# A change to a kernel

A Trainium2 kernel in raw Bass. Each change is traced through the code before it is run; then its result is given, and at the end why.

## The inputs

From the reference program:

~~~python
D_MODEL = 2048
BATCH = 1
SEQ = 256
DEPTH = 1
DEC_BATCH = 8
DEC_SEQ = 8
PAST_LEN = 256
PAGE_SIZE = 128
MIX_WIDTH = D_MODEL
ATTN_WIDTH = MIX_WIDTH // 2
POOL_WIDTH = MIX_WIDTH - ATTN_WIDTH
N_HEADS = 8
HEAD_DIM = ATTN_WIDTH // (2 * N_HEADS)
V_DIM = 2 * HEAD_DIM
ROT_DIM = HEAD_DIM // 4
ROPE_THETA = 500000.0
POOL_WINDOWS = (2, 4, 8, 16)
N_POOL_GROUPS = len(POOL_WINDOWS)
POOL_GROUP_WIDTH = POOL_WIDTH // N_POOL_GROUPS
POOL_HIST = max(POOL_WINDOWS) - 1
IN_WIDTH = 3 * ATTN_WIDTH + POOL_WIDTH
D_FF = 4 * D_MODEL
N_MOD = 6
Q_BLOCK = 128
EPS = 1e-6
kernel_name = "hymba_diffattn_pool_decoder_step"
_drawn_inputs = setup_inputs
def setup_inputs(seed: int = 0) -> dict:
    key = jax.random.key(seed)
    ks = jax.random.split(key, 28)
    n_pages = PAST_LEN // PAGE_SIZE
    n_used = DEC_BATCH * n_pages
    n_phys = (n_used * 5) // 4
    def nrm(k, shape, s):
        return jax.random.normal(k, shape, jnp.float32) * s
    def gain(k, shape):
        return 1.0 + 0.05 * jax.random.normal(k, shape, jnp.float32)
    page_table = jax.random.permutation(ks[7], n_phys)[:n_used].reshape(DEC_BATCH, n_pages).astype(jnp.int32)
    return {
        "x_prompt": nrm(ks[0], (BATCH, SEQ, D_MODEL), 1.0),
        "x_sample": nrm(ks[1], (DEC_BATCH, DEC_SEQ, D_MODEL), 1.0),
        "cache_k": nrm(ks[2], (DEPTH, n_phys, PAGE_SIZE, N_HEADS, 2 * HEAD_DIM), 1.0),
        "cache_v": nrm(ks[3], (DEPTH, n_phys, PAGE_SIZE, N_HEADS, V_DIM), 1.0),
        "state_pool": nrm(ks[4], (DEPTH, DEC_BATCH, POOL_HIST, POOL_WIDTH), 1.0),
        "page_table": page_table,
        "c_prompt": nrm(ks[5], (BATCH, D_MODEL), 1.0),
        "c_sample": nrm(ks[6], (DEC_BATCH, D_MODEL), 1.0),
        "w_ada": nrm(ks[8], (DEPTH, D_MODEL, N_MOD * D_MODEL), 0.5 * D_MODEL ** -0.5),
        "b_ada": nrm(ks[9], (DEPTH, N_MOD * D_MODEL), 0.01),
        "g_pre_mix": gain(ks[10], (DEPTH, D_MODEL)),
        "w_in": nrm(ks[11], (DEPTH, D_MODEL, IN_WIDTH), D_MODEL ** -0.5),
        "lambda_q1": nrm(ks[12], (DEPTH, HEAD_DIM), 0.1),
        "lambda_k1": nrm(ks[13], (DEPTH, HEAD_DIM), 0.1),
        "lambda_q2": nrm(ks[14], (DEPTH, HEAD_DIM), 0.1),
        "lambda_k2": nrm(ks[15], (DEPTH, HEAD_DIM), 0.1),
        "g_subln": gain(ks[16], (DEPTH, V_DIM)),
        "w_pool": nrm(ks[17], (DEPTH, N_POOL_GROUPS, POOL_GROUP_WIDTH, POOL_GROUP_WIDTH), POOL_GROUP_WIDTH ** -0.5),
        "pool_scale": gain(ks[18], (DEPTH, POOL_WIDTH)),
        "w_out": nrm(ks[19], (DEPTH, MIX_WIDTH, D_MODEL), MIX_WIDTH ** -0.5),
        "g_post_mix": gain(ks[20], (DEPTH, D_MODEL)),
        "g_pre_ffn": gain(ks[21], (DEPTH, D_MODEL)),
        "w_ff1": nrm(ks[22], (DEPTH, D_MODEL, D_FF), D_MODEL ** -0.5),
        "w_ff2": nrm(ks[23], (DEPTH, D_FF, D_MODEL), D_FF ** -0.5),
        "g_post_ffn": gain(ks[24], (DEPTH, D_MODEL)),
    }
def setup_inputs(seed=0):
    import zlib
    import numpy as np
    out = dict(_drawn_inputs(seed))
    spreads = {}
    factors = {'b_ada': 3.722,
     'lambda_q1': 4.184,
     'lambda_q2': 189.112,
     'lambda_k2': 3.123,
     'g_subln': 5.7,
     'pool_scale': 5.326,
     'g_post_mix': 3.906,
     'g_pre_ffn': 3.647,
     'g_post_ffn': 4.078}
    for name, (base, spread) in spreads.items():
        noise = np.random.default_rng([zlib.crc32(name.encode()), seed]).standard_normal(out[name].shape)
        drawn = base * np.exp(spread * noise) if base else spread * noise
        out[name] = __import__('jax').numpy.asarray(drawn.astype(out[name].dtype))
    for name, factor in factors.items():
        out[name] = (out[name] * factor).astype(out[name].dtype)
    return out
~~~

## The kernel

This version passes the check below. Parts that the changes do not touch are left out, as marked.

~~~python
import concourse.bass as bass
from concourse import mybir
import numpy as np
P = 128
D = 2048
KT = D // P
NP_, NS = 256, 64
T = NP_ + NS
SEQS, STEPS = 8, 8
NSEQ = 1 + SEQS
HEADS, HD = 8, 64
PAST, PAGE, PAGES = 256, 128, 2
# ... lines 13 to 17 left out
SCALE = HD ** -0.5
# ... lines 19 to 21 left out
QUARTERS, Q_GROUPS, U_GROUPS, OUT_GROUPS = 4, 2, 2, 4
STREAM = 8 + 12 * QUARTERS + 12 * Q_GROUPS + 8 * (U_GROUPS + OUT_GROUPS) + 36 * GROUPS
DENSE = [2, 5, 8, 11]
# ... lines 25 to 30 stand in the diff
FFN_C4 = OUT_C4 + OUT_GROUPS
BANK_LEAD = 4 * QUARTERS - 2 * Q_C4
U_ORDER = [6, 7, 4, 5, 2, 3, 0, 1]
PIECES = [("dve", 0, 4), ("pool", 11, 14), ("dve", 4, 8), ("pool", 14, KT), ("dve", 8, 11)]
# ... lines 35 to 38 left out
G_PRE_MIX, G_POST_MIX, G_PRE_FFN, G_POST_FFN, G_POOL, G_SUB, G_END = 0, 16, 32, 48, 64, 72, 73
class Steps:
    def __init__(self, eng, sem):
        self.eng, self.sem, self.base, self.n = eng, sem, 0, 0
    def mark(self, instruction):
        instruction.then_inc(self.sem, 1)
        self.n += 1
    def wait(self):
        self.eng.wait_ge(self.sem, self.base + self.n)
    def then(self, instruction):
        self.mark(instruction)
        self.wait()
# ... lines 51 to 56 left out
def decoder_step(nc, stream, x_cm, c_cm, kc, vc, table_pg, state_cm, w_pool, bias, gains, lam4, trig, consts,
# ... lines 58 to 60 left out
    ds = bass.ds
    base = (nc.sbuf_base + 31) // 32 * 32
    cursor = [base]
    def at(name, shape, dtype, offset):
        return nc.alloc_sbuf_tensor_at(name, shape, dtype, offset=offset)
    def region(nbytes):
        start = cursor[0]
        cursor[0] += (nbytes + 31) // 32 * 32
        assert cursor[0] <= nc.sbuf_usable_end, cursor[0]
        return start
    def own(name, shape, dtype=f32):
        return at(name, shape, dtype, region(4 * int(np.prod(shape[1:]))))
    raw = [own(f"raw{s}", [P, 2048]) for s in range(4)]
    w_hi = [own(f"w_hi{q}", [P, 1024], f32r) for q in range(4)]
    w_lo = [own(f"w_lo{q}", [P, 1024], f32r) for q in range(4)]
# ... lines 76 to 81 stand in the diff
    k_pages = at("k_pages", [P, 2, PAGES, HEADS * PAGE], f32, R_C)
    v_pages = at("v_pages", [P, 2, PAGES, HEADS * P], f32, R_C + 16384)
    v_rows = at("v_rows", [P, 2, HEADS * P], f32, R_C + 32768)
    squares = at("squares", [P, KT, T], f32, R_C)
    normed = at("normed", [P, KT, T], f32, R_C + KT * T * 4)
# ... lines 87 to 94 left out
    dprobs_t = at("dprobs_t", [P, 2, PAGES, P], f32, R_XS + 3072)
    R_A = region(KT * T * 4)
# ... lines 97 to 103 stand in the diff
    q_pick = at("q_pick", [P, 2, HEADS, 32], f32, R_S)
    dnew_t = at("dnew_t", [NS, 2, P], f32, R_S + 2048)
# ... lines 106 to 119 stand in the diff
    ones = own("ones", [P, P])
    silu_c = own("silu_c", [P, KT, NSEQ])
    lam_in = own("lam_in", [HD, 4])
    lam_pr = own("lam_pr", [HD, 2])
    small = own("small", [P, 48])
    pages_sb = own("pages_sb", [1, SEQS * PAGES], i32)
    eps = small[:, 0:1]
    lam_e = small[:, 1:3]
    coef4 = small[:, 3:7]
# ... lines 129 to 139 stand in the diff
    slot_used = [S(f"slot_used{s}") for s in range(4)]
    half_free = S("half_free")
    bank_free = [S(f"bank_free{b}") for b in range(4)]
    first_done = S("first_done")
    hi_ready = S("hi_ready")
# ... lines 145 to 149 left out
    squared, meaned, rooted, normed_s, rstd_s = S("squared"), S("meaned"), S("rooted"), S("normed_s"), S("rstd_s")
    ada_copied, sel_done, mod_done = S("ada_copied"), S("sel_done"), S("mod_done")
    gate_done, mod_sum = S("gate_done"), S("mod_sum")
    prompt_mod, sample_mod, h_hi_s, h_ready = S("prompt_mod"), S("sample_mod"), S("h_hi_s"), S("h_ready")
# ... lines 154 to 165 left out
    hist_set, state_loaded, pooled, poolw_loaded, y_done, y_hi, pooled_ready = [S(n) for n in (
        "hist_set", "state_loaded", "pooled", "poolw_loaded", "y_done", "y_hi", "pooled_ready")]
# ... lines 168 to 176 stand in the diff
    def wait_chunk(eng, c4, j):
        eng.wait_ge(half_free, 8 * c4 + (2 * j + 6))
    def quarter_use(g):
        return 2 + 3 * g
    def out_use(n):
        return 2 + 3 * (QUARTERS + Q_GROUPS) + 2 * (U_GROUPS + n)
    def ffn_use(g):
        return out_use(OUT_GROUPS) + 9 * g
# ... lines 185 to 189 left out
    def fill_ada(f):
        c4, use, off, j = fill(f)
# ... lines 192 to 196 left out
    def seq_view(ap):
        return ap.rearrange("p k (q b) -> p k q b", b=SEQS)
    def bcast_seq(ap9):
        k = ap9.shape[1]
        return ap9[:, :, 1:NSEQ].unsqueeze(2).to_broadcast([P, k, STEPS, SEQS])
# ... lines 202 to 211 stand in the diff
                continue
            part = back[:, first:end, :]
            mine.then(eng.tensor_tensor(part, part, rstd[:, :].unsqueeze(1).to_broadcast([P, end - first, T]), ALU.mult))
            eng.tensor_tensor(x[:, first:end, :], x[:, first:end, :], part, ALU.add).then_inc(done, 1)
# ... lines 216 to 218 left out
    def _(sp):
        with sp.Fori(0, STREAM // 4) as i:
            for s in range(4):
                sp.wait_ge(slot_used[s], 2 * i + 2)
                for h in range(2):
                    half = slice(h * 1024, (h + 1) * 1024)
# ... lines 225 to 231 stand in the diff
    def _(act):
        mine = Steps(act, astep)
# ... lines 234 to 236 left out
        for dst, src in ((tab[:, :], consts), (gain[:, :], gains), (ada_bias[:, :, :], bias)):
            act.dma_start(dst, src).then_inc(tables_loaded, 16)
        act.wait_ge(c_loaded, 16)
        act.activation(c_exp[:, :, :], silu_c[:, :, :], ACT.Exp, scale=-1.0).then_inc(c_exped, 1)
# ... lines 241 to 246 left out
        def copy_parts(turn):
            act.wait_ge(parts_summed, turn + 1)
            act.activation(rstd[:, :], bank[5][:, 0:T], ACT.Copy).then_inc(parts_copied, 1)
        def root(src, need_mean, width):
            act.wait_ge(meaned, need_mean)
            act.activation(rstd[:, :], src, ACT.Sqrt, bias=eps, scale=1.0 / width).then_inc(rooted, 1)
        def ada_copy(nb, use, off):
            slot, u = use_of(use, off)
            act.wait_ge(slot_used[slot], 2 * u + 4)
            act.wait_ge(sel_done, nb + 1)
            act.activation(ada_rows[:, :], ADA[:, :], ACT.Copy).then_inc(ada_copied, 1)
        def hi_half(c4, use, off, j, h):
            slot, u = use_of(use, off)
            act.wait_ge(raw_loaded[slot][h], 16 * (u + 1))
            act.wait_ge(half_free, 8 * c4 + (2 * j + h + 1))
            act.activation(w_hi[2 * (j % 2) + h][:, :], raw[slot][:, h * 1024:(h + 1) * 1024], ACT.Copy).then_inc(
                hi_ready, 1)
        def block4(c4, use, offs, following, evac, t, ada_nb=None):
# ... lines 265 to 276 left out
        def freed(ins, j):
            ins.then_inc(bank_free[j % 2], 1)
# ... lines 279 to 404 left out
        def pool_hi(n):
            act.wait_ge(y_done, n + 1)
            tile = U_ORDER[n]
            act.activation(m_hi[:, HEADS + tile, :], Y_BANKS[n % 4][:, 0:T], ACT.Copy,
                           scale=gain[:, G_POOL + tile:G_POOL + tile + 1]).then_inc(y_hi, 1)
        attn_hi(slice(0, 4), slice(0, NP_), 4)
        act.wait_ge(sub_mean, 5)
        act.activation(sub_sq[:, :, NP_:T], bank[3][:, :].rearrange("p (h t) -> p h t", t=NS), ACT.Sqrt, bias=eps).then_inc(
# ... lines 413 to 415 left out
            pool_hi(n)
# ... lines 417 to 461 stand in the diff
                if nxt is not None:
                    for h in range(2):
                        hi_half(*nxt, h)
                if last:
                    act.wait_ge(bank_free[j % 2], 2 * c4 + (BANK_LEAD + j // 2 + 2))
                    act.wait_ge(sq_summed, 4 * t + (j + KT + 1))
                    act.activation(out_sq[j % 2][:, :], back[:, ds(4 * t + j, 1), :].rearrange("p a t -> p (a t)"),
                                   ACT.Square).then_inc(squared, 1)
# ... lines 470 to 476 stand in the diff
                block4(c4 + 1 + t, use + 2 + t, PLAIN, (c4 + 2 + t, use + 3 + t, 0, 0),
# ... lines 478 to 481 left out
        mlp_group(0, first=True)
# ... lines 483 to 489 stand in the diff
        dve.memset(ADA[:, :], 0.0).then_inc(slot_used[0], 2)
        dve.memset(ones[:, :], 1.0 / P).then_inc(ones_set, 1)
        mine.mark(dve.memset(eps, EPS))
        mine.mark(dve.memset(coef4, 1.0))
        for n, (sem, by) in enumerate([(slot_used[1], 2), (slot_used[2], 2), (slot_used[3], 2), (half_free, 4), (bank_free[0], 1),
                                       (bank_free[1], 1), (bank_free[2], 1), (bank_free[3], 1), (ada_copied, 1),
                                       (sel_done, 1), (mod_done, 1), (sq_summed, 2), (hidden, 2)]):
            dve.memset(small[:, 32 + n:33 + n], float(n)).then_inc(sem, by)
# ... lines 498 to 511 left out
        def invert_root(turn):
            dve.wait_ge(rooted, turn + 1)
            dve.reciprocal(rstd[:, :], rstd[:, :]).then_inc(rstd_s, 1)
            dve.wait_ge(rstd_s, turn + 1)
        def times_rstd(dst, src, g):
            return dve.tensor_tensor(dst[:, 4 * g:4 * g + 4, :], src[:, 4 * g:4 * g + 4, :],
                                     rstd[:, :].unsqueeze(1).to_broadcast([P, 4, T]), ALU.mult)
# ... lines 519 to 527 left out
        def lo_half(c4, use, off, j, h):
            slot, u = use_of(use, off)
            dve.wait_ge(hi_ready, 8 * c4 + (2 * j + h + 1))
            q = 2 * (j % 2) + h
            dve.tensor_tensor(w_lo[q][:, :], raw[slot][:, h * 1024:(h + 1) * 1024], w_hi[q][:, :],
                              ALU.subtract).then_inc(slot_used[slot], 1)
        def block4(c4, use, offs, following, evac, t, ada_nb=None):
# ... lines 535 to 544 left out
        def scale_gain(first_block, g0):
            dve.scalar_tensor_tensor(gate[:, :, :], mod_of(first_block), 1.0,
                                     gain[:, g0:g0 + KT].unsqueeze(2).to_broadcast([P, KT, NSEQ]),
                                     ALU.add, ALU.mult).then_inc(gate_done, 1)
# ... lines 549 to 757 left out
        def pool_lo(n):
            dve.wait_ge(y_hi, n + 1)
            tile = U_ORDER[n]
            dve.scalar_tensor_tensor(m_lo[:, HEADS + tile, :], Y_BANKS[n % 4][:, 0:T], gain[:, G_POOL + tile:G_POOL + tile + 1],
                                     m_hi[:, HEADS + tile, :], ALU.mult, ALU.subtract).then_inc(pooled_ready, 1)
# ... lines 763 to 770 left out
            pool_lo(n)
# ... lines 772 to 825 stand in the diff
            mine.then(dve.tensor_tensor(relu2[j % 2][:, :], relu[j % 2][:, :], relu[j % 2][:, :], ALU.mult))
            hi = m_hi[:, ds(n, 1), :].rearrange("p a t -> p (a t)")
            mine.then(dve.tensor_copy(hi, relu2[j % 2][:, :]))
            dve.tensor_tensor(m_lo[:, ds(n, 1), :].rearrange("p a t -> p (a t)"), relu2[j % 2][:, :], hi,
                              ALU.subtract).then_inc(hidden, 1)
        def evac_ff2(c4, j, t):
            n = 4 * t + j
            wait_chunk(dve, c4, j)
            tile = back[:, ds(n, 1), :].rearrange("p a t -> p (a t)")
# ... lines 835 to 841 stand in the diff
            dve.tensor_tensor(seq_view(back[:, tile, NP_:T]), seq_view(back[:, tile, NP_:T]), bcast_seq(gate[:, tile, :]),
                              ALU.mult)
            dve.tensor_tensor(back[:, tile, 0:NP_], back[:, tile, 0:NP_], gate[:, tile, 0:1].to_broadcast([P, 1, NP_]),
                              ALU.mult).then_inc(prompt_gated, 1)
# ... lines 846 to 852 stand in the diff
                mine.enter(t, 8)
# ... lines 854 to 858 left out
            if last:
                evac = evac_last
                dve.wait_ge(mod_done, GATE2 + 5)
# ... lines 862 to 867 left out
        mlp_group(0, first=True)
        outer = Steps(dve, dstep)
        outer.base, outer.n = mine.base, mine.n
        with dve.Fori(0, GROUPS - 2) as turn:
            outer.enter(turn, 32)
            mine.base, mine.n = outer.base, 0
# ... lines 874 to 880 stand in the diff
    def _(pool):
        mine = Steps(pool, pstep)
        pool.dma_start(pages_sb[:, :], table_pg).then_inc(pg_loaded, 16)
        mine.then(pool.memset(k_cm, 0.0))
        pool.memset(small[:, 29:30], 0.0).then_inc(sums_zeroed, 1)
        pool.wait_ge(meaned, 1)
        pool.memset(v_cm[:, :, :], 0.0).then_inc(sums_zeroed, 1)
        def modulate_part(count, gates, g, shift):
            pool.wait_ge(gate_done, gates)
            pool.wait_ge(normed_s, count)
            tiles = slice(4 * g, 4 * g + 4)
# ... lines 892 to 971 left out
        pool_tile(7)
# ... lines 973 to 1011 stand in the diff
            pe.matmul(bank[5][:, 0:T], ones[:, :], sq_sum[:, :], start=True, stop=True).then_inc(meaned, 1)
        def sum_parts(turn):
            pieces = [(4 * g, 4 * g + 4) for g in range(4)] if turn == 0 else [(a, b) for _, a, b in PIECES]
            n = 0
            for piece, (first, end) in enumerate(pieces):
                pe.wait_ge(squared, 4 * turn + piece + 1)
                for k in range(first, end):
                    rows = slice(n % 4 * 32, n % 4 * 32 + 32)
# ... lines 1020 to 1022 left out
        def mean_of_parts(turn):
            pe.wait_ge(parts_copied, turn + 1)
            pe.matmul(bank[5][:, 0:T], ones[:, :], rstd[:, :], start=True, stop=True).then_inc(meaned, 1)
# ... lines 1026 to 1035 left out
        def ada_turn(nb):
            pe.wait_ge(ada_copied, nb + 2)
            pe.wait_ge(mod_done, nb + 1)
            for t in range(4):
                last = pe.transpose(MODT[:, t * P:(t + 1) * P], ada_rows[:, t * P:(t + 1) * P], ident)
            last.then_inc(sel_done, 1)
# ... lines 1042 to 1054 left out
        def super4(sb_c4, use, nb, xh, xl, ready):
            for j in range(4):
                ada_chunk(nb, use, 2 * j, j)
                for h in range(2):
                    product_half(sb_c4, use, SUPER[j], j, h, xh, xl, ready)
            ada_turn(nb)
        def plain4(c4, use, xh, xl, ready):
            for j in range(4):
                for h in range(2):
                    product_half(c4, use, PLAIN[j], j, h, xh, xl, ready)
        pe.wait_ge(ones_set, 1)
        pe.wait_ge(lam_pred, 1)
        pe.matmul(bank[6][:, 0:2], ones[0:HD, :], lam_pr[:, :], start=True, stop=True).then_inc(lam_summed, 1)
# ... lines 1068 to 1073 left out
        pe.wait_ge(tables_loaded, 48)
        ada_turn(0)
# ... lines 1076 to 1087 stand in the diff
        with pe.Fori(0, QUARTERS) as g:
            use = quarter_use(g)
            for j in range(4):
                a = 2 * (j % 2) + 1
                ada_chunk(2 + 2 * g + j // 2, use, DENSE_ADA[j // 2][a], a)
                if j == 0:
                    pe.wait_ge(h_ready, g + 1)
                slot, u = use_of(use, DENSE[j])
# ... lines 1096 to 1114 left out
        def fill_half(f, h):
            c4, use, off, j = fill(f)
            adas, done = fill_ada(f)
# ... lines 1118 to 1124 stand in the diff
            if h == 1 and done is not None:
                ada_turn(done)
        for h in range(2):
            fill_half(0, h)
        for b in range(4):
            pe.wait_ge(bank_free[b], 4 * QUARTERS + 1)
        for t in range(6):
# ... lines 1132 to 1134 left out
            rows = P if tile < 2 else NS
# ... lines 1136 to 1267 left out
        def mix_wait(h, part):
            if part == 0:
# ... lines 1270 to 1294 stand in the diff
        with pe.Fori(1, GROUPS) as g:
            mlp_group(g)
        pe.wait_ge(sq_summed, 2 + 2 * KT)
        mean_of_sum()
    block.__exit__(None, None, None)
def shape_tables():
    tab = np.zeros((P, C_END), np.float32)
    rows = np.arange(P)
# ... lines 1303 to 1327 left out
def weight_stream(w_ada, w_in, w_out, w_ff1, w_ff2):
    def ada_block(nb):
        part, column = ADA_ORDER[nb]
        first = part * D + column * 512
        part = w_ada[:, first:first + 512].reshape(4, 4, P, 512)
# ... lines 1333 to 1340 stand in the diff
        ada = [c for nb in blocks for c in ada_block(nb)]
        out = []
        for n in range(len(products) + len(ada)):
            out.append(products[places.index(n)] if n in places else ada.pop(0))
        return out
    first_q, first_k, first_v, first_u = 0, 8, 16, 24
# ... lines 1347 to 1353 stand in the diff
        chunks += place([chunk(w_in, first_u + U_ORDER[4 * n + j]) for j in range(4)], SUPER, (14 + n,))
    for n in range(OUT_GROUPS):
# ... lines 1356 to 1362 stand in the diff
    return np.ascontiguousarray(rows.reshape(rows.shape[0], -1, P).transpose(2, 1, 0))
# ... lines 1364 to 1405 left out
~~~

## The check

Each version is built for the chip and then run in the instruction-level simulator with its race detector on. The run must end, and the outputs must be finite and agree with the reference within bounds. A version can fail by a data race, a semaphore race, a deadlock, NaN or inf, wrong values, a read of memory that it has not written, or a refusal by the build. The simulator fills memory that was never written with NaN and refuses most reads of bytes that still belong to an earlier tile. The race detector takes semaphore waits and drains, with what follows from them, as order. Queue order serves between TensorE's matmuls and transposes, except in the row-tile case below; on another engine it does not order a compute instruction's write after an earlier compute instruction's read, whatever the distance. It also counts as data races, when nothing orders them, two engines on one PSUM bank and 32-partition quadrant, reads included; two matmuls from different row tiles of one tiling mode into one bank and quadrant; and two Pool instructions in which different Q7 cores both read or both write the same 16 partitions, the cores being counted from each operand's start partition. A wait on an engine's compute instruction covers its earlier compute instructions. Most reads of SBUF or PSUM bytes last written under another tensor's name are refused, padding included.

## Change 1, to the kernel above

~~~diff
--- before.py
+++ after.py
@@ -25,6 +25,9 @@
 DENSE_ADA = [[0, 1, 3, 4], [6, 7, 9, 10]]
 SUPER = [1, 3, 5, 7]
 PLAIN = [0, 1, 2, 3]
+FIRST, FIRST_ADA = [0, 4, 6, 7], [1, 2, 3, 5]
+TOKENS = [0, 128, 192]
+PAIRS = KT // 2
 Q_C4 = QUARTERS
 U_C4 = Q_C4 + Q_GROUPS
 OUT_C4 = U_C4 + U_GROUPS
@@ -76,6 +79,7 @@
     R_H = region(2 * KT * T * 4)
     h_hi, h_lo = at("h_hi", [P, KT, T], f32r, R_H), at("h_lo", [P, KT, T], f32r, R_H + KT * T * 4)
     pool_w = at("pool_w", [P, POOL_GROUPS, 2, 256], f32, R_H)
+    x_scaled, m_scaled = at("x_scaled", [P, KT, T], f32, R_H), at("m_scaled", [P, KT, T], f32, R_H + KT * T * 4)
     R_C = region(2 * KT * T * 4)
     m_hi, m_lo = at("m_hi", [P, KT, T], f32r, R_C), at("m_lo", [P, KT, T], f32r, R_C + KT * T * 4)
     v_cm = at("v_cm", [P, HEADS, T], f32, R_C)
@@ -97,7 +101,9 @@
     back = at("back", [P, KT, T], f32, R_A)
     q_cm, k_cm = back[:, 0:HEADS, :], back[:, HEADS:KT, :]
     sub_sq = k_cm
-    v_new = own("v_new", [NS, HEADS * P])
+    R_V = region(HEADS * P * 4)
+    v_new = at("v_new", [NS, HEADS * P], f32, R_V)
+    gated_sq, x_gated, x_sq = [at(n, [P, T], f32, R_V + i * T * 4) for i, n in enumerate(("gated_sq", "x_gated", "x_sq"))]
     ada_rows = own("ada_rows", [P, 512])
     R_S = region(5120)
     rope = [at(f"rope{n}", [P, T], f32, R_S + n * T * 4) for n in range(4)]
@@ -106,14 +112,19 @@
     d_rows = at("d_rows", [P, 512], f32, R_S + 3072)
     out_sq = [at(f"out_sq{n}", [P, T], f32, R_S + n * T * 4) for n in range(2)]
     sq_sum = at("sq_sum", [P, T], f32, R_S + 2 * T * 4)
+    x_sq_sum = at("x_sq_sum", [P, T], f32, R_S + 3 * T * 4)
+    pair = [at(f"pair{n}", [P, 2, T], f32, R_S + n * 2 * T * 4) for n in range(2)]
     relu = [at(f"relu{n}", [P, T], f32, R_S + n * T * 4) for n in range(2)]
     relu2 = [at(f"relu2{n}", [P, T], f32, R_S + (2 + n) * T * 4) for n in range(2)]
     R_T = region(3 * T * 4)
     cos_sin = at("cos_sin", [P, 2, T], f32, R_T)
     rstd = at("rstd", [P, T], f32, R_T + 2 * T * 4)
+    cross_sum, gated_sum = at("cross_sum", [P, T], f32, R_T), at("gated_sum", [P, T], f32, R_T + T * 4)
+    mixed = at("mixed", [P, 2, T], f32, R_T)
     win = [at(f"win{n}", [P, UP + US], f32, R_T + n * 1824) for n in range(2)]
     mod = own("mod", [P, 24, 4, NSEQ])
     gate = own("gate", [P, KT, NSEQ])
+    scale2 = own("scale2", [P, KT, NSEQ])
     tab = own("tab", [P, C_END])
     gain = own("gain", [P, G_END])
     ada_bias = own("ada_bias", [P, 24, 4])
@@ -129,11 +140,14 @@
     coefd = small[:, 7:8]
     nmax, nb4, sums, rsum = small[:, 8:12], small[:, 12:16], small[:, 16:20], small[:, 20:24]
     c_exp = at("c_exp", [P, KT, NSEQ], f32, R_S)
+    root_t, rstd1_t, total_t, rstd2_t = small[:, 8:11], small[:, 11:14], small[:, 14:17], small[:, 17:20]
     ident = tab[:, C_ID:C_ID + P]
     bank = [nc.alloc_psum_tensor(f"bank{n}", [P, 512], f32) for n in range(8)]
     ADA, MODT = bank[2], bank[4]
     Y_BANKS = [bank[5], bank[6], bank[7], bank[3]]
     QUARTER_BANKS = [bank[0], bank[1], bank[3], bank[7]]
+    FIRST_BANKS = [bank[0], bank[1], bank[3], bank[6]]
+    SUMS, RSTD1, RSTD2 = bank[6], bank[5][:, 0:T], bank[7][:, 0:T]
     def S(name):
         return nc.alloc_semaphore(name)
     raw_loaded = [[S(f"raw_loaded{s}_{h}") for h in range(2)] for s in range(4)]
@@ -168,9 +182,14 @@
     sq_summed = S("sq_summed")
     hidden = S("hidden")
     x_again, prompt_gated, sample_gated = S("x_again"), S("prompt_gated"), S("sample_gated")
+    out_squared, crossed, cross_summed, gated_squared, gated_summed, x_squared, x_sq_summed = [S(n) for n in (
+        "out_squared", "crossed", "cross_summed", "gated_squared", "gated_summed", "x_squared", "x_sq_summed")]
+    x_scaled_p, x_scaled_s, m_scaled_p, m_scaled_s = [S(n) for n in ("x_scaled_p", "x_scaled_s", "m_scaled_p", "m_scaled_s")]
+    tokens_summed, total_done, rstd1_wide, rstd2_wide, rstd1_copied = [S(n) for n in (
+        "tokens_summed", "total_done", "rstd1_wide", "rstd2_wide", "rstd1_copied")]
+    pair_mixed, pair_done, pair_shifted, ffn_hi = S("pair_mixed"), S("pair_done"), S("pair_shifted"), S("ffn_hi")
+    residual_scaled, residual_added = S("residual_scaled"), S("residual_added")
     x_dve, x_pool, back_zeroed = S("x_dve"), S("x_pool"), S("back_zeroed")
-    times_gain, sample_times_gain, sample_hi, sample_lo = [S(n) for n in (
-        "times_gain", "sample_times_gain", "sample_hi", "sample_lo")]
     y_stored = S("y_stored")
     def use_of(use, off):
         return off % 4, use + off // 4
@@ -202,10 +221,15 @@
     def mod_of(first_block):
         return mod[:, first_block:first_block + 4, :, :].rearrange("p b t s -> p (b t) s")
     GATE1, SCALE2, SHIFT2, GATE2 = 8, 12, 16, 20
-    def wait_piece(eng, turn, n):
+    def wait_piece(eng, n):
         who = PIECES[n][0]
-        count = sum(1 for p in PIECES[:n + 1] if p[0] == who) + turn * sum(1 for p in PIECES if p[0] == who)
-        eng.wait_ge(x_dve if who == "dve" else x_pool, count)
+        eng.wait_ge(x_dve if who == "dve" else x_pool, sum(1 for p in PIECES[:n + 1] if p[0] == who))
+    def first_chunk(c):
+        return FFN_C4, ffn_use(0), FIRST[c], c
+    def out_next(t, j):
+        if j < 3:
+            return OUT_C4 + t, out_use(t), SUPER[j + 1], j + 1
+        return (OUT_C4 + t + 1, out_use(t + 1), SUPER[0], 0) if t + 1 < OUT_GROUPS else first_chunk(0)
     def update_x(eng, mine, who, done):
         for name, first, end in PIECES:
             if name != who:
@@ -225,7 +249,7 @@
                     sp.dma_start(raw[s][:, half], stream[ds(4 * i + s, 1), :, half].rearrange("a p n -> p (a n)")).then_inc(
                         raw_loaded[s][h], 16)
         for n, (_, first, end) in enumerate(PIECES):
-            wait_piece(sp, 1, n)
+            wait_piece(sp, n)
             sp.dma_start(y_out[:, first:end, :], x[:, first:end, :]).then_inc(y_stored, 16)
         sp.wait_ge(y_stored, 16 * len(PIECES))
     @block.scalar
@@ -417,45 +441,67 @@
         attn_hi(slice(0, 8), slice(NP_, T), 5)
         for n in range(3, 8):
             pool_hi(n)
+        def scale_x(n):
+            act.wait_ge(x_sq_summed, n)
+            act.activation(x_sq[:, :], x[:, n, :], ACT.Square).then_inc(x_squared, 1)
+            act.activation(x_scaled[:, n, 0:NP_], x[:, n, 0:NP_], ACT.Copy, scale=scale2[:, n, 0:1]).then_inc(x_scaled_p, 1)
         def evac_out(c4, j, t):
             n = 4 * t + j
-            act.activation(back[:, ds(n, 1), :].rearrange("p a t -> p (a t)"), bank[j % 2][:, 0:T], ACT.Copy)
-            act.wait_ge(sq_summed, 4 * t + (j + 1))
-            freed(act.activation(out_sq[j % 2][:, :], bank[j % 2][:, 0:T], ACT.Square), j)
+            act.wait_ge(sq_summed, n + 1)
+            act.activation(out_sq[j % 2][:, :], bank[j % 2][:, 0:T], ACT.Square).then_inc(out_squared, 1)
+            act.wait_ge(sample_gated, n + 1)
+            freed(act.activation(back[:, n, 0:NP_], bank[j % 2][:, 0:NP_], ACT.Copy, scale=gate[:, n, 0:1]), j)
+            act.wait_ge(bank_free[j % 2], 2 * c4 + (BANK_LEAD + j // 2 + 2))
+            act.wait_ge(gated_summed, n)
+            act.activation(gated_sq[:, :], back[:, n, :], ACT.Square).then_inc(gated_squared, 1)
+            act.activation(m_scaled[:, n, 0:NP_], back[:, n, 0:NP_], ACT.Copy, scale=scale2[:, n, 0:1]).then_inc(m_scaled_p, 1)
         def ffn_first(g):
             return (FFN_C4 + 8 * g, ffn_use(g), SUPER[0], 0)
-        first_of_mlp = (FFN_C4, ffn_use(0) + 1, PLAIN[0], 0)
-        with act.Fori(0, OUT_GROUPS - 1) as t:
-            block4(OUT_C4 + t, out_use(t), SUPER, (OUT_C4 + 1 + t, out_use(t + 1), SUPER[0], 0), evac_out, t, SHIFT2 + t)
-        t = OUT_GROUPS - 1
-        block4(OUT_C4 + t, out_use(t), SUPER, None, evac_out, t, SHIFT2 + t)
-        root(bank[5][:, 0:T], 2, KT)
-        ada_copy(GATE2, ffn_use(0), 3)
+        act.wait_ge(x_again, 16)
+        act.wait_ge(gate_done, 6)
+        for t in range(OUT_GROUPS):
+            for j in range(4):
+                for h in range(2):
+                    hi_half(*out_next(t, j), h)
+                if j == 3:
+                    ada_copy(SHIFT2 + t, out_use(t), 6)
+                scale_x(4 * t + j)
+                wait_chunk(act, OUT_C4 + t, j)
+                evac_out(OUT_C4 + t, j, t)
+        act.wait_ge(tokens_summed, 1)
+        act.activation(root_t, SUMS[:, 0:3], ACT.Sqrt, bias=eps, scale=1.0 / KT).then_inc(rooted, 1)
+        act.wait_ge(total_done, 1)
+        act.activation(root_t, total_t, ACT.Sqrt, bias=eps, scale=1.0 / KT).then_inc(rooted, 1)
+        shift = mod_of(SHIFT2)
+        def pair_hi(g):
+            u = pair[g % 2]
+            if g == 6:
+                act.wait_ge(mod_done, SHIFT2 + 3 + 2)
+            act.wait_ge(pair_done, g + 1)
+            for i in range(2):
+                k = 2 * g + i
+                act.activation(h_hi[:, k, 0:NP_], u[:, i, 0:NP_], ACT.Identity, bias=shift[:, k, 0:1])
+            act.wait_ge(pair_shifted, g + 1)
+            act.activation(h_hi[:, 2 * g:2 * g + 2, NP_:T], u[:, :, NP_:T], ACT.Copy).then_inc(ffn_hi, 1)
+        hi_half(*first_chunk(1), 0)
+        pair_hi(0)
+        hi_half(*first_chunk(1), 1)
+        pair_hi(1)
+        act.wait_ge(rstd1_wide, 1)
+        act.activation(rstd[:, :], RSTD1, ACT.Copy).then_inc(rstd1_copied, 1)
+        pair_hi(2)
         for h in range(2):
-            hi_half(*first_of_mlp, h)
-        def x_times_gain(tiles):
-            act.wait_ge(gate_done, 6)
-            for k in tiles:
-                i = act.activation(normed[:, k, 0:NP_], x[:, k, 0:NP_], ACT.Copy, scale=gate[:, k, 0:1])
-            i.then_inc(times_gain, 1)
-        for n, (_, first, end) in enumerate(PIECES):
-            wait_piece(act, 0, n)
-            act.activation(squares[:, first:end, :], x[:, first:end, :], ACT.Square).then_inc(squared, 1)
-        x_times_gain(range(11, 13))
-        copy_parts(1)
-        x_times_gain(range(13, KT))
-        root(bank[5][:, 0:T], 3, KT / 4)
-        shift = mod_of(SHIFT2)
-        for g in range(4):
-            act.wait_ge(normed_s, 4 + g + 1)
-            for k in range(4 * g, 4 * g + 4):
-                i = act.activation(h_hi[:, k, 0:NP_], normed[:, k, 0:NP_], ACT.Identity, bias=shift[:, k, 0:1])
-            i.then_inc(h_hi_s, 1)
-            act.wait_ge(sample_mod, 4 + g + 1)
-            act.activation(h_hi[:, 4 * g:4 * g + 4, NP_:T], normed[:, 4 * g:4 * g + 4, NP_:T], ACT.Copy).then_inc(sample_hi, 1)
-        def evac_ff1(g, c4, j, t):
+            hi_half(*first_chunk(2), h)
+        for g in range(3, 6):
+            pair_hi(g)
+        ada_copy(GATE2, ffn_use(0), FIRST_ADA[3])
+        for h in range(2):
+            hi_half(*first_chunk(3), h)
+        for g in range(6, PAIRS):
+            pair_hi(g)
+        def evac_ff1(g, c4, j, t, banks=bank):
             act.wait_ge(hidden, 16 * g + 4 * t + (j + 1))
-            freed(act.activation(relu[j % 2][:, :], bank[j % 2][:, 0:T], ACT.Relu), j)
+            freed(act.activation(relu[j % 2][:, :], banks[j if banks is FIRST_BANKS else j % 2][:, 0:T], ACT.Relu), j)
         def hi_only(c4, use, following, t, last):
             for j in range(4):
                 nxt = (c4, use, PLAIN[j + 1], j + 1) if j < 3 else following
@@ -470,7 +516,11 @@
         def mlp_group(g, first=False, last=False):
             c4, use = FFN_C4 + 8 * g, ffn_use(g)
             if first:
-                block4(c4, use + 1, PLAIN, (c4 + 1, use + 2, 0, 0), lambda c, j, t: evac_ff1(g, c, j, t), 0)
+                for h in range(2):
+                    hi_half(c4 + 1, use + 2, 0, 0, h)
+                for j in range(4):
+                    act.wait_ge(half_free, 8 * c4 + 4 + 7 + j // 2)
+                    evac_ff1(g, c4, j, 0, FIRST_BANKS)
             else:
                 block4(c4, use, SUPER, (c4 + 1, use + 2, 0, 0), lambda c, j, t: evac_ff1(g, c, j, t), 0, GATE2 + g)
             with act.Fori(0, 3) as t:
@@ -483,7 +533,7 @@
         with act.Fori(1, GROUPS - 1) as g:
             mlp_group(g)
         mlp_group(GROUPS - 1, last=True)
-        root(bank[5][:, 0:T], 4, KT)
+        root(bank[5][:, 0:T], 2, KT)
     @block.vector
     def _(dve):
         mine = Steps(dve, dstep)
@@ -772,54 +822,104 @@
         dve.wait_ge(mod_done, GATE1 + 5)
         dve.wait_ge(sample_mod, 4)
         gate_gain(GATE1, G_POST_MIX)
-        dve.wait_ge(gate_done, 5)
-        mine.then(dve.memset(sq_sum[:, :], 0.0))
+        dve.wait_ge(mod_done, SCALE2 + 5)
+        dve.scalar_tensor_tensor(scale2[:, :, :], mod_of(SCALE2), 1.0,
+                                 gain[:, G_PRE_FFN:G_PRE_FFN + KT].unsqueeze(2).to_broadcast([P, KT, NSEQ]),
+                                 ALU.add, ALU.mult).then_inc(gate_done, 1)
+        dve.wait_ge(gate_done, 6)
+        def add_to(total, part, n, done, before=0):
+            if n:
+                dve.wait_ge(done, before + n)
+                dve.tensor_tensor(total[:, :], total[:, :], part, ALU.add).then_inc(done, 1)
+            else:
+                dve.tensor_copy(total[:, :], part).then_inc(done, 1)
         def evac_out(c4, j, t):
+            n = 4 * t + j
+            dve.wait_ge(x_squared, n + 1)
+            add_to(x_sq_sum, x_sq[:, :], n, x_sq_summed)
+            wait_chunk(dve, c4, j)
+            dve.tensor_tensor(seq_view(back[:, n:n + 1, NP_:T]), seq_view(bank[j % 2][:, NP_:T].unsqueeze(1)),
+                              bcast_seq(gate[:, n:n + 1, :]), ALU.mult).then_inc(sample_gated, 1)
+            dve.wait_ge(out_squared, n + 1)
+            add_to(sq_sum, out_sq[j % 2][:, :], n, sq_summed, 2)
             wait_evac(c4, j)
-            n = 4 * t + j
-            dve.tensor_tensor(sq_sum[:, :], sq_sum[:, :], out_sq[j % 2][:, :], ALU.add).then_inc(sq_summed, 1)
-            dve.wait_ge(sq_summed, 4 * t + (j + 3))
-            if j == 3:
-                part = back[:, ds(4 * t, 4), 0:NP_]
-                dve.tensor_tensor(part, part, gate[:, ds(4 * t, 4), 0:1].to_broadcast([P, 4, NP_]), ALU.mult).then_inc(
-                    prompt_gated, 1)
+            dve.tensor_tensor(x_gated[:, :], x[:, n, :], back[:, n, :], ALU.mult).then_inc(crossed, 1)
+            dve.wait_ge(crossed, n + 1)
+            add_to(cross_sum, x_gated[:, :], n, cross_summed)
+            dve.wait_ge(gated_squared, n + 1)
+            add_to(gated_sum, gated_sq[:, :], n, gated_summed)
         def ffn_first(g):
             return (FFN_C4 + 8 * g, ffn_use(g), SUPER[0], 0)
-        first_of_mlp = (FFN_C4, ffn_use(0) + 1, PLAIN[0], 0)
-        with dve.Fori(0, OUT_GROUPS - 1) as t:
-            block4(OUT_C4 + t, out_use(t), SUPER, (OUT_C4 + 1 + t, out_use(t + 1), SUPER[0], 0), evac_out, t, SHIFT2 + t)
-        t = OUT_GROUPS - 1
-        block4(OUT_C4 + t, out_use(t), SUPER, None, evac_out, t, SHIFT2 + t)
-        dve.wait_ge(mod_done, SCALE2 + 5)
-        dve.wait_ge(sample_gated, 4)
-        dve.wait_ge(prompt_gated, 4)
-        scale_gain(SCALE2, G_PRE_FFN)
-        dve.wait_ge(x_again, 16)
-        invert_root(1)
-        update_x(dve, mine, "dve", x_dve)
-        dve.wait_ge(gate_done, 6)
-        dve.wait_ge(x_dve, 3)
-        for k in range(11):
-            mine.mark(dve.tensor_scalar(normed[:, k, 0:NP_], x[:, k, 0:NP_], gate[:, k, 0:1], None, ALU.mult))
-        mine.wait()
-        lo_half(*first_of_mlp, 0)
-        dve.wait_ge(times_gain, 2)
-        dve.wait_ge(sample_times_gain, 4)
-        invert_root(2)
+        for t in range(OUT_GROUPS):
+            for j in range(4):
+                for h in range(2):
+                    lo_half(*out_next(t, j), h)
+                evac_out(OUT_C4 + t, j, t)
+            if t + 1 < OUT_GROUPS:
+                mod_add(SHIFT2 + t)
+        def invert_tokens(dst, turn):
+            dve.wait_ge(rooted, turn)
+            dve.reciprocal(dst, root_t).then_inc(rstd_s, 1)
+        invert_tokens(rstd1_t, 2)
+        dve.wait_ge(rstd_s, 2)
+        dve.wait_ge(tokens_summed, 4)
+        mine.then(dve.tensor_tensor(total_t, SUMS[:, 9:12], rstd1_t, ALU.mult))
+        mine.then(dve.scalar_tensor_tensor(total_t, SUMS[:, 6:9], 2.0, total_t, ALU.mult, ALU.add))
+        mine.then(dve.tensor_tensor(total_t, total_t, rstd1_t, ALU.mult))
+        mine.then(dve.tensor_tensor(total_t, SUMS[:, 3:6], total_t, ALU.add))
+        dve.tensor_scalar(total_t, total_t, 0.0, None, ALU.max).then_inc(total_done, 1)
+        invert_tokens(rstd2_t, 3)
         shift = mod_of(SHIFT2)
-        for pair in range(2):
-            for g in (2 * pair, 2 * pair + 1):
-                times_rstd(normed, normed, g).then_inc(normed_s, 1)
-            dve.wait_ge(normed_s, 4 + 2 * pair + 2)
-            for g in (2 * pair, 2 * pair + 1):
-                dve.wait_ge(h_hi_s, 4 + g + 1)
-                for k in range(4 * g, 4 * g + 4):
-                    last = dve.scalar_tensor_tensor(h_lo[:, k, 0:NP_], normed[:, k, 0:NP_], shift[:, k, 0:1],
-                                                    h_hi[:, k, 0:NP_], ALU.add, ALU.subtract)
-                last.then_inc(h_ready, 1)
-                if g == 2:
-                    lo_half(*first_of_mlp, 1)
-        mod_add(GATE2)
+        def two_of(row):
+            return row.unsqueeze(1).to_broadcast([P, 2, T])
+        def pair_gated(g):
+            tiles = slice(2 * g, 2 * g + 2)
+            dve.wait_ge(m_scaled_p, 2 * g + 2)
+            dve.wait_ge(m_scaled_s, g // 2 + 1)
+            dve.wait_ge(x_scaled_p, 2 * g + 2)
+            dve.wait_ge(x_scaled_s, g // 2 + 1)
+            if g == 0:
+                dve.wait_ge(rstd1_wide, 1)
+            else:
+                dve.wait_ge(pair_done, g)
+            dve.tensor_tensor(mixed[:, :, :], m_scaled[:, tiles, :], two_of(RSTD1), ALU.mult).then_inc(pair_mixed, 1)
+        def pair_scaled(g):
+            tiles = slice(2 * g, 2 * g + 2)
+            dve.wait_ge(pair_mixed, 2 * g + 1)
+            dve.tensor_tensor(mixed[:, :, :], x_scaled[:, tiles, :], mixed[:, :, :], ALU.add).then_inc(pair_mixed, 1)
+            dve.wait_ge(pair_mixed, 2 * g + 2)
+            if g == 0:
+                dve.wait_ge(rstd2_wide, 1)
+            if g > 1:
+                dve.wait_ge(h_ready, 4 + g - 1)
+            dve.tensor_tensor(pair[g % 2][:, :, :], mixed[:, :, :], two_of(RSTD2), ALU.mult).then_inc(pair_done, 1)
+            dve.wait_ge(pair_done, g + 1)
+            part = seq_view(pair[g % 2][:, :, NP_:T])
+            dve.tensor_tensor(part, part, bcast_seq(shift[:, tiles, :]), ALU.add).then_inc(pair_shifted, 1)
+        def pair_lo(g):
+            dve.wait_ge(pair_shifted, g + 1)
+            dve.wait_ge(ffn_hi, g + 1)
+            for i in range(2):
+                k = 2 * g + i
+                dve.scalar_tensor_tensor(h_lo[:, k, 0:NP_], pair[g % 2][:, i, 0:NP_], shift[:, k, 0:1], h_hi[:, k, 0:NP_],
+                                         ALU.add, ALU.subtract)
+            dve.tensor_tensor(h_lo[:, 2 * g:2 * g + 2, NP_:T], pair[g % 2][:, :, NP_:T], h_hi[:, 2 * g:2 * g + 2, NP_:T],
+                              ALU.subtract).then_inc(h_ready, 1)
+        pair_gated(0)
+        pair_scaled(0)
+        for g in range(PAIRS):
+            if g == 3:
+                mod_add(SHIFT2 + 3)
+                dve.wait_ge(mod_done, SHIFT2 + 3 + 2)
+            if g in (1, 2):
+                lo_half(*first_chunk(1), g - 1)
+            elif g + 1 < PAIRS:
+                pair_gated(g + 1)
+            pair_lo(g)
+            if g in (1, 2):
+                pair_gated(g + 1)
+            if g + 1 < PAIRS:
+                pair_scaled(g + 1)
         def evac_ff1(g, c4, j, t):
             n = 4 * t + j
             wait_evac(c4, j)
@@ -835,7 +935,7 @@
             dve.tensor_tensor(tile, bank[j % 2][:, 0:T], tile, ALU.add).then_inc(bank_free[j % 2], 1)
         def evac_last(c4, j, t):
             evac_ff2(c4, j, t)
-            dve.wait_ge(squared, 4 * t + (4 + len(PIECES) + j + 1))
+            dve.wait_ge(squared, 4 * t + (4 + j + 1))
             dve.tensor_tensor(sq_sum[:, :], sq_sum[:, :], out_sq[j % 2][:, :], ALU.add).then_inc(sq_summed, 1)
             dve.wait_ge(sq_summed, 4 * t + (j + KT + 3))
             tile = ds(4 * t + j, 1)
@@ -846,7 +946,11 @@
         def mlp_group(g, first=False, last=False):
             c4, use = FFN_C4 + 8 * g, ffn_use(g)
             if first:
-                block4(c4, use + 1, PLAIN, (c4 + 1, use + 2, 0, 0), lambda c, j, t: evac_ff1(g, c, j, t), 0)
+                for h in range(2):
+                    lo_half(c4 + 1, use + 2, 0, 0, h)
+                for j in range(4):
+                    evac_ff1(g, c4, j, 0)
+                mod_add(GATE2)
             else:
                 block4(c4, use, SUPER, (c4 + 1, use + 2, 0, 0), lambda c, j, t: evac_ff1(g, c, j, t), 0, GATE2 + g)
             with dve.Fori(0, 3) as t:
@@ -874,7 +978,7 @@
             mlp_group(turn + 1)
         mine.base, mine.n = outer.start + (GROUPS - 2) * 32, 0
         mlp_group(GROUPS - 1, last=True)
-        dve.wait_ge(prompt_gated, 4 + KT)
+        dve.wait_ge(prompt_gated, KT)
         invert_root(3)
         update_x(dve, mine, "dve", x_dve)
     @block.gpsimd
@@ -973,39 +1077,40 @@
         pool.wait_ge(y_done, 8)
         pool.wait_ge(dpv_done, 4)
         pool.dma_start(x[:, :, :], x_cm).then_inc(x_again, 16)
-        pool.wait_ge(gate_done, 5)
+        pool.wait_ge(gate_done, 6)
+        pool.wait_ge(x_again, 16)
         for g in range(4):
-            pool.wait_ge(bank_free[1], BANK_LEAD + 2 * (OUT_C4 + g) + 3)
             tiles = slice(4 * g, 4 * g + 4)
-            part = seq_view(back[:, tiles, NP_:T])
-            pool.tensor_tensor(part, part, bcast_seq(gate[:, tiles, :]), ALU.mult).then_inc(sample_gated, 1)
+            pool.tensor_tensor(seq_view(x_scaled[:, tiles, NP_:T]), seq_view(x[:, tiles, NP_:T]), bcast_seq(scale2[:, tiles, :]),
+                               ALU.mult).then_inc(x_scaled_s, 1)
+        for g in range(4):
+            tiles = slice(4 * g, 4 * g + 4)
+            pool.wait_ge(sample_gated, 4 * g + 4)
+            pool.tensor_tensor(seq_view(m_scaled[:, tiles, NP_:T]), seq_view(back[:, tiles, NP_:T]), bcast_seq(scale2[:, tiles, :]),
+                               ALU.mult).then_inc(m_scaled_s, 1)
+        for c in (2, 3):
+            c4, use, off, j = first_chunk(c)
+            slot, _ = use_of(use, off)
+            for h in range(2):
+                pool.wait_ge(hi_ready, 8 * c4 + (2 * j + h + 1))
+                q = 2 * (j % 2) + h
+                pool.tensor_tensor(w_lo[q][:, :], raw[slot][:, h * 1024:(h + 1) * 1024], w_hi[q][:, :],
+                                   ALU.subtract).then_inc(slot_used[slot], 1)
         def update_pieces(turn, gated):
             pool.wait_ge(prompt_gated, gated)
             pool.wait_ge(rstd_s, 2 * turn + 2)
             update_x(pool, mine, "pool", x_pool)
-        pool.wait_ge(sample_gated, 4)
-        pool.wait_ge(x_again, 16)
-        update_pieces(0, 4)
-        pool.wait_ge(gate_done, 6)
-        pool.wait_ge(x_dve, 3)
-        pool.wait_ge(x_pool, 2)
+        pool.wait_ge(rstd1_copied, 1)
+        pool.wait_ge(h_ready, 4 + PAIRS)
         for g in range(4):
             tiles = slice(4 * g, 4 * g + 4)
-            pool.tensor_tensor(seq_view(normed[:, tiles, NP_:T]), seq_view(x[:, tiles, NP_:T]), bcast_seq(gate[:, tiles, :]),
-                               ALU.mult).then_inc(sample_times_gain, 1)
-        for pair in range(2):
-            for g in (2 * pair, 2 * pair + 1):
-                pool.wait_ge(normed_s, 4 + g + 1)
-                part = seq_view(normed[:, 4 * g:4 * g + 4, NP_:T])
-                pool.tensor_tensor(part, part, bcast_seq(mod[:, SHIFT2 + g, :, :]), ALU.add).then_inc(sample_mod, 1)
-            pool.wait_ge(sample_mod, 4 + 2 * pair + 2)
-            for g in (2 * pair, 2 * pair + 1):
-                tiles = slice(4 * g, 4 * g + 4)
-                pool.wait_ge(sample_hi, g + 1)
-                pool.tensor_tensor(h_lo[:, tiles, NP_:T], normed[:, tiles, NP_:T], h_hi[:, tiles, NP_:T],
-                                   ALU.subtract).then_inc(sample_lo, 1)
+            pool.tensor_tensor(back[:, tiles, :], back[:, tiles, :], rstd[:, :].unsqueeze(1).to_broadcast([P, 4, T]),
+                               ALU.mult).then_inc(residual_scaled, 1)
+            pool.wait_ge(residual_scaled, g + 1)
+            pool.tensor_tensor(x[:, tiles, :], x[:, tiles, :], back[:, tiles, :], ALU.add).then_inc(residual_added, 1)
+        pool.wait_ge(residual_added, 4)
         pool.memset(back[:, :, :], 0.0).then_inc(back_zeroed, 1)
-        update_pieces(1, 4 + KT)
+        update_pieces(1, KT)
     @block.tensor
     def _(pe):
         def mean_of_sum():
@@ -1076,12 +1181,8 @@
         for a in range(4):
             ada_chunk(1, 1, a, a)
         ada_turn(1)
-        def h_wait(turn):
-            def wait(h, part):
-                pe.wait_ge(h_ready, 4 * turn + 2 * h + (part + 1))
-                if turn:
-                    pe.wait_ge(sample_lo, 2 * h + (part + 1))
-            return wait
+        def h_wait(h, part):
+            pe.wait_ge(h_ready, 2 * h + (part + 1))
         def first_ada(g, use, pair):
             ada_chunk(2 + 2 * g + pair // 2, use, DENSE_ADA[pair // 2][2 * (pair % 2)], 2 * (pair % 2))
         first_ada(0, quarter_use(0), 0)
@@ -1118,7 +1219,7 @@
             if h == 0:
                 for nb, place, a in adas[-1:]:
                     ada_chunk(nb, use, place, a)
-            product_half(c4, use, off, j, h, h_hi, h_lo, h_wait(0))
+            product_half(c4, use, off, j, h, h_hi, h_lo, h_wait)
             if h == 0 and f + 1 < 8:
                 nb, place, a = fill_ada(f + 1)[0][0]
                 ada_chunk(nb, fill(f + 1)[1], place, a)
@@ -1270,25 +1371,57 @@
                 pe.wait_ge(*((pooled_ready, 8) if h else (attn_ready, 3)))
         with pe.Fori(0, OUT_GROUPS) as t:
             super4(OUT_C4 + t, out_use(t), SHIFT2 + t, m_hi, m_lo, mix_wait)
-        pe.wait_ge(sq_summed, 2 + KT)
-        mean_of_sum()
-        for a in range(4):
-            ada_chunk(GATE2, ffn_use(0), a, a)
-        sum_parts(1)
-        ada_turn(GATE2)
-        mean_of_parts(1)
+        for a in range(3):
+            ada_chunk(GATE2, ffn_use(0), FIRST_ADA[a], a)
+        for n, (total, sem, need) in enumerate(((sq_sum, sq_summed, 2 + KT), (x_sq_sum, x_sq_summed, KT),
+                                                (cross_sum, cross_summed, KT), (gated_sum, gated_summed, KT))):
+            pe.wait_ge(sem, need)
+            for i in range(3):
+                last = pe.matmul(SUMS[:, 3 * n + i:3 * n + i + 1], total[:, TOKENS[i]:TOKENS[i] + P], ones[:, 0:1],
+                                 start=True, stop=True)
+            last.then_inc(tokens_summed, 1)
+        def widen(out, row, turn, done):
+            pe.wait_ge(rstd_s, turn)
+            for i in range(3):
+                picked = ident[:, 64:P] if i == 2 else ident
+                last = pe.matmul(out[:, i * P:min(T, i * P + P)], row[:, i:i + 1].to_broadcast([P, P]), picked,
+                                 start=True, stop=True)
+            last.then_inc(done, 1)
+        widen(RSTD1, rstd1_t, 2, rstd1_wide)
+        widen(RSTD2, rstd2_t, 3, rstd2_wide)
+        for i in range(2):
+            pe.wait_ge(bank_free[i], 2 * FFN_C4 + (BANK_LEAD + 1))
+        for c in range(4):
+            c4, use, off, j = first_chunk(c)
+            slot, u = use_of(use, off)
+            for h in range(2):
+                pe.wait_ge(slot_used[slot], 2 * u + (3 + h))
+            for k in range(4):
+                if k % 2 == 0:
+                    pe.wait_ge(h_ready, 4 + 2 * c + k // 2 + 1)
+                for i in range(4):
+                    q, at_k = 2 * (j % 2) + i // 2, (4 * (i % 2) + k) * P
+                    for n, (w, v) in enumerate(((w_hi, h_hi), (w_hi, h_lo), (w_lo, h_hi))):
+                        last = pe.matmul(FIRST_BANKS[i][:, 0:T], w[q][:, at_k:at_k + P], v[:, 4 * c + k, :],
+                                         start=(c == 0 and k == 0 and n == 0), stop=(c == 3 and k == 3 and n == 2))
+                    if k == 3 and i % 2:
+                        last.then_inc(half_free, 1)
+            if c == 1:
+                ada_chunk(GATE2, ffn_use(0), FIRST_ADA[3], 3)
+            if c == 2:
+                ada_turn(GATE2)
         def hidden_wait(g):
             def wait(h, part):
                 pe.wait_ge(hidden, 16 * g + (2 + 8 * h + 4 * part + 4))
             return wait
+        def h_there(h, part):
+            pass
         def mlp_group(g):
             c4, use = FFN_C4 + 8 * g, ffn_use(g)
-            if isinstance(g, int):
-                plain4(c4, use + 1, h_hi, h_lo, h_wait(1))
-            else:
-                super4(c4, use, GATE2 + g, h_hi, h_lo, h_wait(1))
+            if not isinstance(g, int):
+                super4(c4, use, GATE2 + g, h_hi, h_lo, h_there)
             with pe.Fori(0, 3) as t:
-                plain4(c4 + 1 + t, use + 2 + t, h_hi, h_lo, h_wait(1))
+                plain4(c4 + 1 + t, use + 2 + t, h_hi, h_lo, h_there)
             with pe.Fori(0, 4) as t:
                 plain4(c4 + 4 + t, use + 5 + t, m_hi, m_lo, hidden_wait(g))
         mlp_group(0)
@@ -1333,8 +1466,8 @@
         return [part[a].transpose(1, 0, 2).reshape(P, 2048) for a in range(4)]
     def chunk(w, col, row=0):
         return w[row:row + D, col * P:(col + 1) * P].reshape(KT, P, P).transpose(1, 0, 2).reshape(P, 2048)
-    def quarter_chunk(g, tiles):
-        rows = w_in[g * 512:(g + 1) * 512]
+    def quarter_chunk(w, g, tiles):
+        rows = w[g * 512:(g + 1) * 512]
         return np.concatenate([rows[:, c * P:(c + 1) * P].reshape(4, P, P).transpose(1, 0, 2).reshape(P, 512)
                                for c in tiles], axis=1)
     def place(products, places, blocks):
@@ -1347,7 +1480,7 @@
     vk = [first_v + n for n in range(8)] + [first_k + n for n in range(8)]
     chunks = ada_block(0) + ada_block(1)
     for g in range(QUARTERS):
-        chunks += place([quarter_chunk(g, vk[4 * j:4 * j + 4]) for j in range(4)], DENSE, (2 + 2 * g, 3 + 2 * g))
+        chunks += place([quarter_chunk(w_in, g, vk[4 * j:4 * j + 4]) for j in range(4)], DENSE, (2 + 2 * g, 3 + 2 * g))
     for n in range(Q_GROUPS):
         chunks += place([chunk(w_in, first_q + 4 * n + j) for j in range(4)], DENSE, (10 + 2 * n, 11 + 2 * n))
     for n in range(U_GROUPS):
@@ -1356,7 +1489,9 @@
         chunks += place([chunk(w_out, 4 * n + j) for j in range(4)], SUPER, (16 + n,))
     for g in range(GROUPS):
         up = [chunk(w_ff1, 16 * g + n) for n in range(16)]
-        chunks += place(up[:4], SUPER if g else [4, 5, 6, 7], (20 + g,)) + up[4:] + [chunk(w_ff2, n, g * D) for n in range(16)]
+        if g == 0:
+            up[:4] = [quarter_chunk(w_ff1, c, range(4)) for c in range(4)]
+        chunks += place(up[:4], SUPER if g else FIRST, (20 + g,)) + up[4:] + [chunk(w_ff2, n, g * D) for n in range(16)]
     assert len(chunks) == STREAM
     return np.stack(chunks)
 def channel_major(rows):
~~~

### Trace

1. Hunks in order.
- Constants FIRST, FIRST_ADA, TOKENS, PAIRS.
- x_scaled and m_scaled overlay R_H. gated_sq, x_gated, x_sq overlay v_new in R_V. x_sq_sum and pair overlay R_S. cross_sum, gated_sum, mixed overlay R_T. scale2 is new, with small-column names.
- FIRST_BANKS = banks 0, 1, 3, 6; SUMS = bank 6, RSTD1 = bank 5, RSTD2 = bank 7.
- New semaphores (out_squared to residual_added); wait_piece loses its turn; first_chunk and out_next are added.
- ACT: scale_x, a new evac_out, two small Sqrts, pair_hi, a rstd copy, first-group evacuation.
- DVE: scale2, running sums, token algebra, the pair pipeline, GATE2 mod_add moved.
- Pool: sample scaling, two lo chunks, the residual update.
- PE: SUMS matmuls, widen, the quarter-wise first FFN group.
- Stream: quarter_chunk takes w; group 0 uses FIRST.

2. Bytes. T*4 = 1280. R_V holds 4096 and the three overlays need 3840. R_S holds 5120: x_sq_sum ends at 5120, and pair 0 and 1 take 0-2560 and 2560-5120. R_T holds 3840: cross_sum and gated_sum take 0-2560 and mixed the same, clear of rstd at 2560. All fit. The growth is scale2, 16*9*4 = 576 bytes.

3. Does x_scaled trample pool_w, or x_sq trample v_new, while PE still reads them? ACT passes `act.wait_ge(y_done, n + 1)` for n = 7 and then `act.wait_ge(x_again, 16)`. Pool issues that load only after `pool.wait_ge(y_done, 8)` and `pool.wait_ge(dpv_done, 4)`. These waits cover pool_w and the sample PV work; the exact v_new reads are in omitted lines.

4. Can evac_out start? DVE waits mod_done SCALE2+5 = 17, which needs blocks 0 to 15. The U groups carry blocks 14 and 15, and their mod_add lines are left out. PE's ada_turn(16) needs `mod_done, nb + 1` = 17 as well. Then scale2 raises gate_done to 6, which ACT and Pool await. No cycle shows in the printed lines.

5. First trip of evac_out, t = 0, j = 0, n = 0, bank 0. ACT runs scale_x(0), then `wait_chunk(act, OUT_C4 + t, j)`, then `act.wait_ge(sq_summed, n + 1)`, that is >= 1. sq_summed starts at 2 from the memset list, so this passes. ACT then issues `act.activation(out_sq[j % 2][:, :], bank[j % 2][:, 0:T], ACT.Square)`.
DVE waits `x_squared, n + 1` = 1, copies x_sq into x_sq_sum, then waits the same chunk and issues `dve.tensor_tensor(seq_view(back[:, n:n + 1, NP_:T]), seq_view(bank[j % 2][:, NP_:T].unsqueeze(1)), ...)`.
Both read bank 0 on 128 partitions. Does anything order the two?

6. From Square to the DVE read: DVE waits on `out_squared` only after its bank read. x_squared comes from scale_x, ahead of Square on ACT's queue, so it does not cover Square. From the DVE read to Square: ACT waits `sample_gated, n + 1` only after Square, ahead of the Copy. half_free releases both together. Neither direction has an edge.
The Trainium skill's page on PSUM says ScalarE and VectorE reads of one bank and quadrant collide, reads against reads included, even at different columns. The check counts this as a data race.

7. Middle trip n = 5 (t = 1, j = 1, bank 1): ACT waits sq_summed >= 6, which is the add for n = 3. DVE waits x_squared 6. The same pair is open again. At n = 15, bank 1, it is no different. The earlier version's evac_out had only ACT read these banks, so the pair is new.

8. Rest of evac_out. back[:, n, NP_:T] by DVE precedes ACT's use through sample_gated. The prompt Copy frees the bank, and DVE's wait_evac precedes `x_gated`. gated_sq is reused only after `gated_summed, n`. x_gated is rewritten only after the previous trip's cross_summed, which add_to awaits from n = 1 on, ahead of the next trip's `crossed`. For x_gated at n = 1, the wait for cross_summed 1 comes after the rewrite, so the previous reader needs another edge. That reader is followed on DVE by the gated_sum add; the next sample_gated from DVE reaches ACT, whose bank_free comes back through wait_evac. This closes.

9. Token sums. PE issues four triples into bank 6, each raising tokens_summed. ACT waits `tokens_summed, 1` and reads `SUMS[:, 0:3]`, while PE may still write columns 3 to 11 of the same bank: PE waits on sums that are already complete or still coming, never on `rooted`. That is a second unordered PSUM pair. DVE's reads after `tokens_summed, 4` are ordered against PE, and ACT's is behind `rooted`.

10. Widen and pairs. ACT's `act.activation(rstd[:, :], RSTD1, ACT.Copy)` follows pair_hi(1). DVE's pair_lo(1) waits ffn_hi 2, which precedes that copy, and pair_gated(2) then reads RSTD1 with waits m_scaled_p 6, x_scaled_p 6 and pair_done 2, none of them after the copy. Bank 5 is read by both engines unordered. pair_gated(1) is ordered by pair_shifted 2, and pair_gated(3) by ffn_hi 3.

11. Overlay of pair on sq_sum and x_sq_sum, and of mixed on cross_sum and gated_sum: DVE passes `dve.wait_ge(tokens_summed, 4)` after PE's reads, so it is ordered. pair reuse waits `h_ready, 4 + g - 1`, which follows ffn_hi of pair g - 2.

12. Deadlock in the first FFN group? Chunks 0, 4, 6, 7 take slots 0, 0, 2, 3, and ada 1, 2, 3, 5 take slots 1, 2, 3, 1. c = 0 needs h_ready 6 (pairs 0, 1). hi_half for c = 2 needs half_free 8*c4 + 5, met by c = 0's i = 1 increment on top of the initial 4. ada_turn(GATE2) needs mod_done 21, given by DVE's mod_add(19) at g = 3, before PE's c = 2 is complete. Everything advances.

13. Counters: rooted goes 1, 2, 3, 4 and rstd_s the same; `update_pieces(1, KT)` waits 4, and the last root waits meaned 2. These agree.

14. Weighing. Three PSUM pairs are unordered: the out evacuation (met first, in all 16 trips), SUMS, and RSTD1. The first rests wholly on printed lines and appears whichever engine runs first, since no semaphore links the two reads. No deadlock or build refusal precedes it in what is printed. The forecast is a data race on bank 0 between ACT's Square and DVE's sample gating at the first out tile.

Verdict before the run: it fails with a data race (chance of passing: 4 in 100).

### Result

The version failed with a data race.

~~~text
PsumBankConflict: PSUM bank conflict (core 0): DVE READ(bank0) and the earlier Activation READ(bank0) both use PSUM bank 0, partitions 0-31, and nothing orders them: the earlier instruction is Activation instruction #228 and engine DVE is only synchronized with Activation instructions through #226.
Prior Instruction I-735 : ACT Activation wait:S[sq_summed]>=1 out=[dt.float32@out_sq0_94_set:[[320, 128], [1, 320]]] in=[dt.float32@bank0_set:[[512, 128], [1, 320]], 0, 1, 0] func=ActivationFunctionType.Square  update:S[out_squared]++1
Current Instruction I-2769 : DVE TensorTensor wait:S[half_free]>=70 out=[dt.float32@back_81_set+256:[[5120, 128], [1, 64]]] in=[dt.float32@bank0_set+256:[[512, 128], [1, 64]], dt.float32@gate_112_set+1:[[144, 128], [9, 1], [0, 8], [1, 8]]] op=AluOpType.mult  update:S[sample_gated]++1
~~~

## Trying a fix

Steps 5 and 6 found it: Activation #228 is the Square at `sq_summed` >= 1; the DVE read waits `half_free` >= 8*8+6 = 70 and knows Activation only through #226. `out_squared` must be awaited before that read. Steps 9 and 10 name the same slip on SUMS and RSTD1.

~~~diff
--- before.py
+++ after.py
@@ -469,5 +469,5 @@
                 wait_chunk(act, OUT_C4 + t, j)
                 evac_out(OUT_C4 + t, j, t)
-        act.wait_ge(tokens_summed, 1)
+        act.wait_ge(tokens_summed, 4)
         act.activation(root_t, SUMS[:, 0:3], ACT.Sqrt, bias=eps, scale=1.0 / KT).then_inc(rooted, 1)
         act.wait_ge(total_done, 1)
@@ -839,7 +839,7 @@
             add_to(x_sq_sum, x_sq[:, :], n, x_sq_summed)
             wait_chunk(dve, c4, j)
+            dve.wait_ge(out_squared, n + 1)
             dve.tensor_tensor(seq_view(back[:, n:n + 1, NP_:T]), seq_view(bank[j % 2][:, NP_:T].unsqueeze(1)),
                               bcast_seq(gate[:, n:n + 1, :]), ALU.mult).then_inc(sample_gated, 1)
-            dve.wait_ge(out_squared, n + 1)
             add_to(sq_sum, out_sq[j % 2][:, :], n, sq_summed, 2)
             wait_evac(c4, j)
@@ -883,4 +883,6 @@
             else:
                 dve.wait_ge(pair_done, g)
+            if g == 2:
+                dve.wait_ge(rstd1_copied, 1)
             dve.tensor_tensor(mixed[:, :, :], m_scaled[:, tiles, :], two_of(RSTD1), ALU.mult).then_inc(pair_mixed, 1)
         def pair_scaled(g):
~~~

Square, sample read and prompt Copy now form one chain per trip. The SUMS read follows all four triples, and `pair_gated(2)` follows the copy of RSTD1. No cycle appears: Square needs only sums of earlier trips, PE's triples never await `rooted`, and ACT's copy needs nothing after pair 1. No bytes or counts change. What remains is a hidden fault in an overlay or omitted wait, since the run stopped at the first out tile. Chance of passing: 77 in 100.

The patched version passed the check.

The pass confirms the whole patch, not each hunk: no run tested the SUMS wait or the RSTD1 wait alone. It was not run on a chip. It cures the fault by ordering the two reads. It gives up their overlap, lets the first Sqrt start only after all four triples, and holds `pair_gated(2)` until the copy. "No bytes or counts change" is loose for `tokens_summed`, awaited at 4 instead of 1.

## Why change 1 failed

The rule, in the check's text and on the Trainium skill's page on PSUM, is that two engines on one bank and quadrant need an order, reads included. Before the change the printed evac_out read the bank on ACT's queue, and DVE took the squares from SBUF, so no second reader met it.

A chip meets the fault when the two reads overlap in time: the PSUM page reports ScalarE-read with VectorE-read raising PSUM_COLLISION, and colliding readers mostly getting wrong data.

The trace in hindsight. Steps 5 and 6 decided it, with the exact pair, bank and trip of the message.

Step 8 is false in "x_gated is rewritten only after the previous trip's cross_summed": `add_to` awaits it after the rewrite. The step's later chain through sample_gated and bank_free is what orders it, although the body of `wait_evac`, which closes the chain, is left out.

The second and third pairs (steps 9 and 10) hold in the printed lines, but the failing run stopped earlier, so no run showed them. The patched version orders both: ACT waits for all four triples, and `pair_gated(2)` waits for the copy of RSTD1.

Steps 3 and 4 rest partly on left-out lines. The pass bears out step 12, that the first FFN group does not deadlock.

To carry over. When an evacuation is split so that ScalarE and VectorE both access one PSUM bank in the same 32-partition quadrant, check that waits, direct or through other instructions, order the two accesses, reads included; a shared wait on the matmul alone leaves them unordered.
